# A change to a kernel

A Trainium2 kernel in raw Bass. Each change is traced through the code before it is run; then its result is given, and at the end why.

## The inputs

From the reference program:

~~~python
D_MODEL = 1024
BATCH = 1
SEQ = 256
DEPTH = 1
CHUNK = 64
D_CONV = D_MODEL
CONV_WIDTH = 31
SSM_EXPAND = 2
D_INNER = SSM_EXPAND * D_MODEL
HEAD_DIM = 64
N_SSM_HEADS = D_INNER // HEAD_DIM
D_STATE = 128
N_GROUPS = 4
SSM_CONV_WIDTH = 4
D_XBC = D_INNER + 2 * N_GROUPS * D_STATE
D_FF = ((8 * D_MODEL // 3 + 255) // 256) * 256
IN_COLS = 2 * D_CONV + D_INNER + D_XBC + N_SSM_HEADS + 2 * D_MODEL
NORM_EPS = 1e-6
LN_EPS = 1e-5
DEPTH_2 = 2
N_MIXERS = 2
A_HEADS = 8
A_DK = 128
A_DV = 128
A_CONV = 5
A_W = A_HEADS * A_DK
A_VW = A_HEADS * A_DV
A_CONV_CH = 2 * A_W + A_VW
A_IN = 2 * A_W + 2 * A_VW + 4 * A_HEADS
B_HEADS = 4
B_DK = 128
B_DV = 256
B_RANK = 16
B_TAU = 16.0
B_KW = B_HEADS * B_DK
B_VW = B_HEADS * B_DV
B_IN = 2 * B_KW + 2 * B_VW + 2 * B_RANK
D_FF_2 = 4 * D_MODEL
DEEPNORM_ALPHA = (2 * DEPTH_2) ** 0.25
DEEPNORM_BETA = (8 * DEPTH_2) ** -0.25
RMS_EPS = 1e-6
N_A_LAYERS = (DEPTH_2 + 1) // 2
N_B_LAYERS = DEPTH_2 // 2
F32 = jnp.float32
def setup_inputs(seed=0):
    out = dict(first_inputs(seed))
    for name, value in second_inputs(seed + 1).items():
        if name != "x":
            out[name + "_2"] = value
    return out
def setup_inputs(seed=0):
    import zlib
    import numpy as np
    out = dict(_drawn_inputs(seed))
    spreads = {}
    factors = {'b_ada_mix': 5.066,
     'conv_dw_b': 8.0,
     'conv_ln_w': 3.951,
     'conv_ln_b': 8.0,
     'ssm_conv_b': 8.0,
     'd_skip': 8.0,
     'ssm_norm_w': 2.867,
     'b_ada_ffn': 4.08,
     'a_norm_g_2': 8.0,
     'b_gate_b_2': 5.967,
     'b_norm_g_2': 8.0}
    for name, (base, spread) in spreads.items():
        noise = np.random.default_rng([zlib.crc32(name.encode()), seed]).standard_normal(out[name].shape)
        drawn = base * np.exp(spread * noise) if base else spread * noise
        out[name] = __import__('jax').numpy.asarray(drawn.astype(out[name].dtype))
    for name, factor in factors.items():
        out[name] = (out[name] * factor).astype(out[name].dtype)
    return out
~~~

## The kernel

This version passes the check below. Parts that the changes do not touch are left out, as marked.

~~~python
import math
from contextlib import ExitStack
import concourse.bass as bass
from concourse import mybir
F32 = mybir.dt.float32
F32R = mybir.dt.float32r
I32 = mybir.dt.int32
ALU = mybir.AluOpType
ACT = mybir.ActivationFunctionType
P = 128
T = 256
NT = T // P
D = 1024
DT = D // P
KT = 8
# ... lines 16 to 33 left out
class Chain:
# ... lines 35 to 42 left out
    def wait(self, back=0):
# ... lines 44 to 47 left out
    def done(self):
        assert self.n - self.start == self.per, (self.n - self.start, self.per)
        self.n, self.off = self.start + self.per * self.times, 0
class Section:
    def __init__(self, name, src, nb, kts=(KT,), lo="vector"):
        self.name, self.src, self.nb, self.kts = name, src, nb, list(kts)
        self.lo = lo
        self.flat = False
        self.chunks = len(self.kts)
def program(nc, a, out):
    def cols(w, c0, kt=KT):
        v = w.rearrange("(k p) c -> p k c", p=P)
        return lambda b: v[:, 0:kt, ds(b * COLS + c0, COLS)]
# ... lines 61 to 66 left out
    OFF_Z, OFF_XBC = 2 * D, 2 * D + D_INNER
    OFF_DT = OFF_XBC + D_INNER + 2 * NG * P
    OFF_G = OFF_DT + NH
    A_QKV, A_Z = 3 * D, 3 * D
    A_BA = A_Z + D
    B_QK, B_V, B_R = D, D, 2 * D
    B_GL = 3 * D
    SECS = [
        Section("conv_b", cols(w_in, D), 4),
        Section("conv_a", cols(w_in, 0), 4),
        Section("xbc", cols(w_in, OFF_XBC), 12, lo="gpsimd"),
        Section("z", cols(w_in, OFF_Z), 8, lo="gpsimd"),
# ... lines 79 to 85 stand in the diff
        Section("a_z", cols(a_in, A_Z), 4, lo="gpsimd"),
        Section("a_out", cols(a["a_w_out_2"][0], 0), 4),
        Section("mlp1_0", cols(a["mlp_w1_2"][0], 0), 16),
        Section("mlp2_0", a["mlp_w2_2"][0], 16, (8, 8, 8, 8)),
        Section("b_qk", cols(b_in, 0), 4),
        Section("b_r", cols(b_in, B_R), 4),
        Section("b_v", cols(b_in, B_V), 4),
        Section("b_out", cols(a["b_w_out_2"][0], 0), 4),
        Section("mlp1_1", cols(a["mlp_w1_2"][1], 0), 16),
        Section("mlp2_1", a["mlp_w2_2"][1], 16, (8, 8, 8, 8)),
# ... lines 96 to 106 stand in the diff
    ADA_REST = [("w_ada_ffn", b) for b in range(8)] + [("w_ada_mix", b) for b in range(8, 12)] + \
        [("w_ada_ffn", b) for b in range(8, 12)]
    ADA_SIDE, ADA_RING = 16, 3
    order = [("ada", n) for n in range(4)]
    w = t = o = 0
    before = None
    for s in SECS:
        s.pos, s.ada = [], []
        s.g0, s.w0, s.t0, s.o0 = len(order), w, t, o
        s.ahead = before is not None and before.lo == s.lo
        if before:
            before.next = s
        for b in range(s.nb):
# ... lines 120 to 128 stand in the diff
    SEC["a_out"].ahead, SEC["a_z"].next = True, None
    for s in SECS:
# ... lines 131 to 137 stand in the diff
    for a_, b_ in zip(SECS, SECS[1:]):
        assert b_.flat or not any(a_.ada[-4:])
    def place(s, b, u):
        return s.pos[b] if s.flat else s.g0 + u
    def kt_of(s, u):
        return s.kts[u % s.chunks]
    def over_blocks(eng, s, body, chain=None, per=0):
        if s.flat:
            for b in range(s.nb):
                body(b, b % 4, b == s.nb - 1, b // 4)
            return
        turns = (s.nb - 1) // 4
# ... lines 150 to 157 left out
        for b in range(4 * turns, s.nb):
            body(b, b % 4, b == s.nb - 1, turns)
    with ExitStack() as ctx:
# ... lines 161 to 184 left out
        def small(name, n, dt=F32):
            ap = at(name, SM + small_at[0] / 256, [P, n], dt)
            small_at[0] += (n + 7) // 8 * 8
            assert small_at[0] <= 3 * 256
# ... lines 189 to 197 left out
        def ar(name, tile, shape, dt=F32):
            return at(name, AR + tile, shape, dt)
# ... lines 200 to 206 left out
        G = ar("G", 62, [P, 16, T])
        CB = ar("CB", 78, [P, NG, 3 * P])
        ADA2B = ar("ADA2B", 17, [P, D])
        DATH = ar("DATH", 21, [P, 2 * NH], F32R)
        DATL = ar("DATL", 21.25, [P, 2 * NH], F32R)
        NEG = ar("NEG", 94, [P, P])
        ADA2A = ar("ADA2A", 78, [P, 2 * D])
        ES = ar("ES", 84, [P, 4, 3 * P])
# ... lines 215 to 220 stand in the diff
        CIN = ar("CIN", 81, [DT, P])
        ADR = [ar(f"ADR{i}", (46, 54, 38)[i], [P, 2 * D]) for i in range(ADA_RING)]
        XIN = ar("XIN", 22, [P, NT, D])
        ADA = ar("ADA", 30, [P, 2 * D])
        MOD = ar("MOD", 95, [P, 48])
        NR = ar("NR", 96, [P, 2, T])
        WIDE = T + 2
        WB = at("WB", 101.75, [P, 8])
        GHI, GLO = {}, {}
# ... lines 230 to 245 left out
        acc_free = sem("acc_free")
        vchain, gchain = sem("vchain"), sem("gchain")
        par_in, x_in, dt_in = sem("par_in"), sem("x_in"), sem("dt_in")
        ada_in = [sem(f"ada_in{i}") for i in range(ADA_RING)]
# ... lines 250 to 260 left out
        n_xc, n_mean, n_sq, n_sum, n_std, n_t, n_hh, n_hl = (sem(f"norm_{k}") for k in
                                                   ("xc", "mean", "sq", "sum", "std", "t", "hh", "hl"))
# ... lines 263 to 268 left out
        def param(name, ap, n):
            prow[name] = sum(r[1] for r in rows)
            rows.append((ap, n))
# ... lines 272 to 290 left out
        NPAR = sum(n for _, n in rows)
        NPT = -(-NPAR // P)
        assert NPT <= 6
# ... lines 294 to 296 left out
        for ap, n in rows:
            done = 0
            while done < n:
                m = min(n - done, P - (r0 + done) % P)
                pieces.append((ap[done:done + m, :], (r0 + done) % P, (r0 + done) // P, m))
# ... lines 302 to 305 left out
        def ada_src(name, b):
            w = a[name][0].rearrange("(k p) c -> p k c", p=P)
            if b < 8:
                return w[:, b, 0:2 * D]
            return w[:, 2 * (b - 8):2 * (b - 8) + 2, 2 * D:3 * D]
        @block.sync
        def _(sp):
            def slot_free(gb, w):
                if not isinstance(gb, int):
                    sp.wait_ge(raw_used, 2 * (w - 3))
                elif gb >= 4:
                    kind, n = order[gb - 4]
                    if kind == "w":
                        sp.wait_ge(raw_used, 2 * (n + 1))
                    else:
                        sp.wait_ge(ada_used, n + 1)
            def load_ada(n):
                name, b = (ADA_FIRST + ADA_REST)[n]
                if 4 <= n < ADA_SIDE:
                    if n >= 4 + ADA_RING:
# ... lines 326 to 340 stand in the diff
                dst = raw[:, gb % 4].rearrange("p k c -> p (k c)")
                if b >= 8:
                    dst = dst.rearrange("p (k c) -> p k c", k=2)
                sp.dma_start(dst, ada_src(name, b)).then_inc(landed[gb % 4], 16)
            for n in range(4):
                load_ada(n)
            sp.dma_start(XIN[:], a["x"][0].rearrange("(t p) d -> p t d", p=P)).then_inc(x_in, 16)
            for n in range(4, 7):
                load_ada(n)
            sp.dma_start(dtb[:, 0:NH], bcast(a["dt_bias"][0], NH)).then_inc(dt_in, 16)
            sp.dma_start(dtb[:, NH:], bcast(a["a_log"][0], NH)).then_inc(dt_in, 16)
            sp.dma_start(dsk[:, 0:NH], bcast(a["d_skip"][0], NH)).then_inc(dt_in, 16)
            sp.dma_start(gab[:, 0:16], bcast(a["a_dt_bias_2"][0].rearrange("d h -> (d h)"), 16)).then_inc(dt_in, 16)
            sp.dma_start(gab[:, 16:32], bcast(a["a_alog_2"][0].rearrange("d h -> (d h)"), 16)).then_inc(dt_in, 16)
            load_ada(7)
            def load(s, b, u, j):
                slot = place(s, b, u) % 4
                slot_free(s.pos[b] if s.flat else b + s.g0, b + s.w0)
                k = kt_of(s, u)
                if s.name == "ffn_in":
                    src = s.src(2 * j + u // 2, u % 2)
                elif s.chunks == 1:
                    src = s.src(b)
                else:
                    pair = 2 * j + u // 2 if s.chunks == 2 else j
# ... lines 366 to 374 stand in the diff
                load(s, b, u, j)
                if not s.flat:
                    return
                w = s.w0 + b
                if 2 <= w < 10:
                    load_ada(8 + w - 2)
                if w in SIDES:
                    w_, src, off, done = SIDES[w]
                    sp.dma_start(w_[:], src.rearrange("(k p) c -> p k c", p=P)[:, :, off:off + NH]).then_inc(done, 16)
            SIDES = {3: (ws1, w_in, OFF_DT, dt_in), 6: (ws2, a_in, A_BA, x_in), 8: (ws3, b_in, B_GL, x_in)}
            for n, s in enumerate(SECS):
                over_blocks(sp, s, lambda b, u, last, j, s=s: with_sides(s, b, u, j))
            sp.wait_ge(out_sem, 16 * 2)
        def landed_wait(eng, s, b, u):
            gb = place(s, b, u)
            eng.wait_ge(landed[gb % 4], 16 * (gb // 4 + 1) + (0 if s.flat else 4 * (b - u)))
# ... lines 391 to 407 left out
        def split_section(eng, split, s, evac, chain=None, per=0, extra=None, mid=None):
# ... lines 409 to 415 left out
            def body(b, u, last, j):
                for h in range(2):
                    if s.name in NORM_OF and b in (0, 2):
                        continue
                    if split and s.name in NORM_OF and b == 1:
# ... lines 421 to 437 left out
        def out_slot(s, u, h, j=0):
            if s.name == "g":
                return h
            if s.chunks == 1:
                return (s.o0 + 2 * u + h) % 4
            if s.chunks == 2:
                return (s.o0 + u // 2 * 2 + h) % 4
            return (s.o0 + h + (2 * j if s.flat else 0)) % 4
        def pe_first(pe, s, rhs, ready, b, u, j):
            hi_part, lo_part = ready
            both = s.name not in NORM_OF
            for h in range(2):
# ... lines 450 to 453 left out
                else:
                    pe.wait_ge(acc_free, 2 * b + s.o0 + h + 1)
# ... lines 456 to 464 left out
                        pe.matmul(acc[:, q, 0:T], wlo[:, slot, i], rhs(i)[0], start=False, stop=False)
            for h in range(2):
                slot, q = (s.t0 + 2 * u + h) % 4, out_slot(s, u, h)
                for i in range(KT):
                    if h == 0:
                        lo_part(i)
# ... lines 471 to 477 stand in the diff
                block_(b, u, last, j)
                if after:
                    after(b)
            over_blocks(pe, s, body)
        def pe_block(pe, s, rhs, free=None, ready=None):
            def body(b, u, last, j, only=(0, 1)):
                k = kt_of(s, u)
                if s.name in NORM_OF and b < 2:
                    if b:
                        pe_early(pe, NORM_OF[s.name])
                    return
                if ready and b == (2 if s.name in NORM_OF else 0):
                    pe_first(pe, s, rhs, ready, b, u, j)
                    return
                k0 = sum(s.kts[:u % s.chunks])
                first, final = u % s.chunks == 0, (u + 1) % s.chunks == 0
                for h in only:
# ... lines 495 to 498 left out
                    if first:
                        if free:
                            free(b, u, h, j)
                        elif s.name == "g":
                            pe.wait_ge(acc_free, 2 * b + s.o0 + h + 3)
                        elif s.chunks == 1:
                            pe.wait_ge(acc_free, 2 * b + s.o0 + h + 1)
                        elif s.chunks == 2:
                            pe.wait_ge(acc_free, 4 * j + s.o0 + u // 2 * 2 + h + 1)
                        else:
                            pe.wait_ge(acc_free, 2 * j + s.o0 + h + (1 if s.flat else 3))
# ... lines 510 to 526 left out
        def hidrhs(k):
# ... lines 528 to 533 left out
        for n, (name, mean, src) in enumerate(norm_list):
            NORM[name] = (n, mean, sum(m for _, m, _ in norm_list[:n]), src)
# ... lines 536 to 541 left out
        RANK = {name: i for i, name in enumerate(EARLY)}
        BEFORE = {"ffn": "w_out", "final": "ffn_down", "ln1_0": "a_out", "ln2_0": "mlp2_0", "ln1_1": "b_out",
                  "ln2_1": "mlp2_1"}
        NORM_BEFORE = {BEFORE[name]: name for name in EARLY}
        def src_ready(eng, name, k):
# ... lines 547 to 550 left out
            else:
                eng.wait_ge(acc_free, SEC[BEFORE[name]].o0 + 4 + k + 1)
        def keep_busy(pe, n):
            for _ in range(n):
# ... lines 555 to 580 left out
        def pe_early(pe, name):
            n, mean, nm, src = NORM[name]
            s, g, hi, lo, w = SEC[EARLY[name]], 8 * RANK[name], GHI[name], GLO[name], width(name)
            o0 = SEC[BEFORE[name]].o0 + 4
# ... lines 585 to 591 left out
            def with_lo(tile, ks):
                i, slot, q = tile
                for k in ks:
                    pe.wait_ge(g_lo, g + k + 1)
                    m = pe.matmul(acc[:, q, 0:w], whi[:, slot, k], lo[:, k, 0:w], start=False, stop=k == 7)
                return m
            def open_(tile):
                i = tile[0]
                pe.wait_ge(hi_ready, s.t0 + i + 1)
                pe.wait_ge(acc_free, s.o0 + i + 1)
# ... lines 602 to 604 left out
            if mean:
                for k in (6, 7):
                    pe.wait_ge(acc_free, o0 + k + 1)
# ... lines 608 to 636 left out
        def act_shift(act, name):
            act.wait_ge(n_mean, MEANS_SHIFT[name])
            act.activation(NR[:, 0], pm[:, 0, 0:T], ACT.Copy, scale=-ALPHA / D).then_inc(n_std, 1)
# ... lines 640 to 655 left out
        def act_first(act, name, ks):
            n, g = NORM[name][0], 8 * RANK[name]
            o0 = SEC[BEFORE[name]].o0 + 4
            for k in ks:
                act.wait_ge(acc_free, o0 + k + 1)
# ... lines 661 to 665 left out
        def early_act(act, name):
            n, mean = NORM[name][0], NORM[name][1]
            last = SEC[BEFORE[name]].nb - 1
            e = SEC[EARLY[name]]
            def more(b):
                if not isinstance(b, int):
# ... lines 672 to 703 left out
        def early_dve(v, c, name):
            e, last = SEC[EARLY[name]], SEC[BEFORE[name]].nb - 1
            o0 = SEC[BEFORE[name]].o0 + 4
            n, mean = NORM[name][0], NORM[name][1]
            def add(dst, x, y):
                c.link(v.tensor_tensor(dst, x, y, ALU.add))
# ... lines 710 to 712 left out
            def more(b):
                if not isinstance(b, int):
                    return
                if is_long(name):
                    if b == last - 3 and mean:
                        v.wait_ge(acc_free, o0 + 6)
# ... lines 719 to 729 left out
                else:
# ... lines 731 to 734 left out
                    if b == 1 and mean:
                        v.wait_ge(acc_free, o0 + 4)
                        add(XP[:, 0:2], X[:, 0:2], X[:, 2:4])
                        add(XP[:, 0], XP[:, 0], XP[:, 1])
                    elif b == 2:
                        if mean:
                            v.wait_ge(acc_free, o0 + 6)
# ... lines 742 to 777 left out
        def evac_ready(eng, s, b, h):
            if s.name in NORM_OF and b < 2:
                eng.wait_ge(scaled, 4 * RANK[NORM_OF[s.name]] + 2 * b + h + 1)
            else:
                tile_done(eng, s, b, h)
        def evac_bias(s, b, u, h):
            if s.name in NORM_OF and b < 2:
                return WB[:, 4 * b + 2 * h + 1:4 * b + 2 * h + 2]
            return 0.0
        def norm_act(act, name, shift, dst=None, between=None):
# ... lines 788 to 797 left out
            if name in EARLY:
                x, size = (NR[:, 1], 1) if mean else (pm[:, 1, 0:T], D)
# ... lines 800 to 810 left out
            else:
                act.wait_ge(n_sum, n + 1)
                inv_sqrt(act, NR[:, 1], pm[:, 1, 0:T], D, 1 if mean else 0, n_std)
            if between:
                between()
            for k in range(DT):
# ... lines 817 to 821 left out
                else:
                    d_ = (HH if dst is None else dst)[:, k]
# ... lines 824 to 827 left out
        def inv_sqrt(act, dst, x, size, eps, done):
            act.activation(dst, x, ACT.Ln, bias=sc[:, eps:eps + 1], scale=1.0 / size).then_inc(ln_ok, 1)
            ln_count[0] += 1
            act.wait_ge(ln_ok, ln_count[0])
            act.activation(dst, dst, ACT.Exp, scale=-0.5).then_inc(done, 1)
        ln_count = [0]
        def norm_dve(v, c, name, scale, shift, between=None, first=None):
# ... lines 835 to 842 left out
            if mean:
                v.wait_ge(n_mean, MEANS[name])
                if e:
                    c.link(v.tensor_scalar(NR[:, 0], pm[:, 0, 0:T], -1.0 / D, None, ALU.mult))
                    c.link(v.scalar_tensor_tensor(NR[:, 1], pm[:, 0, 0:T], -1.0 / D, NR[:, 0], ALU.mult, ALU.mult))
                    split_lo(v, e, 1, 1, 1)
                    v.wait_ge(n_sum, n + 1)
                    v.scalar_tensor_tensor(NR[:, 1], pm[:, 1, 0:T], 1.0 / D, NR[:, 1], ALU.mult, ALU.subtract)                     .then_inc(n_xc, 1)
                for k in range(DT):
                    v.scalar_tensor_tensor(src[:, k], pm[:, 0, 0:T], -1.0 / D, src[:, k], ALU.mult, ALU.add)\
# ... lines 853 to 881 left out
        def norm_pool(pool, name, shift, dst):
# ... lines 883 to 885 left out
            for k in range(DT):
                pool.wait_ge(n_t, 8 * n + k + 1)
                if name in ("ln1_0", "ln2_0"):
                    pool.tensor_scalar(dst[:, k], SQ[name][:, k], shift(k), ALPHA, ALU.add, ALU.mult).then_inc(full_ok, 1)
                else:
                    pool.tensor_scalar(dst[:, k], SQ[name][:, k], shift(k) if shift else 0.0, None, ALU.add)\
# ... lines 892 to 902 left out
        VT = ar("VT", 32, [P, NT, D])
# ... lines 904 to 929 left out
        VT2 = ar("VT2", 8, [P, NT, D])
# ... lines 931 to 943 left out
        XOUT = ar("XOUT", 0, [P, NT, D])
# ... lines 945 to 951 left out
        dat_ok, cum_p, lnd_ok, bias_ok, cg_ok, sgate_ok = (sem(k) for k in (
            "dat_ok", "cum_p", "lnd_ok", "bias_ok", "cg_ok", "sgate_ok"))
# ... lines 954 to 957 left out
        hid_lo = sem("hid_lo")
        mask2 = sem("mask2")
        yz_ok, hid_ok = sem("yz_ok"), sem("hid_ok")
# ... lines 961 to 982 left out
        XA, ab_, nb = small("XA", 32), small("ab_", 16), small("nb", 16)
        EV = {"xbc": 0, "ffn_in": 24, "a_qkv": 46, "mlp1_0": 70, "mlp1_1": 102}
# ... lines 985 to 991 left out
        def alternate(t_, b, lo=0, n=4 * P):
            v = t_[:, 0, lo:lo + 1]
# ... lines 994 to 996 left out
        def across(u, i, lo, step, n):
            v = bank(u, i)[:, lo:lo + 1]
# ... lines 999 to 1001 left out
        def ffn_in_pe(pe):
            s = SEC["ffn_in"]
            def free(b, u, h, j):
# ... lines 1005 to 1007 left out
                else:
                    pe.wait_ge(acc_free, 4 * m + s.o0 + 2 * h + 2)
# ... lines 1010 to 1016 left out
            pe_section(pe, s, hrhs, free=free, after=rest_sums3, ready=(lambda k: pe.wait_ge(n_hh, 8 * HN["ffn"] + k + 1),
                                                                lambda k: pe.wait_ge(n_hl, 8 * HN["ffn"] + k + 1)))
        @block.gpsimd
        def _(pool):
# ... lines 1021 to 1024 left out
            pool.nop().then_inc(masks, 1)
# ... lines 1026 to 1038 left out
            pool.nop().then_inc(masks, 1)
# ... lines 1040 to 1046 left out
            lo_section(SEC["xbc"])
# ... lines 1048 to 1064 left out
            pool.nop().then_inc(mask2, 1)
# ... lines 1066 to 1069 left out
            for b in range(3, s.nb):
                for h in range(2):
                    split_lo(pool, s, b, b % 4, h)
            for h in range(2):
                split_lo(pool, SEC["a_z"], 0, 0, h)
            lo_section(SEC["a_z"])
# ... lines 1076 to 1095 left out
            def sums_to(dst, lv, d):
                b = 1 << lv
                n_ = P // (2 * b)
                c.link(pool.memset(dst.bitcast(F32), 1.0))
                left, right = (dst.rearrange("p (n t b) -> p n t b", t=2, b=b)[:, :, side] for side in range(2))
# ... lines 1101 to 1111 left out
            pool.nop().then_inc(gz, 1)
# ... lines 1113 to 1118 left out
            pool.nop().then_inc(w_ok, 1)
# ... lines 1120 to 1123 left out
        def _(act):
# ... lines 1125 to 1143 left out
            def conv_b(b, u, h, j):
                tile_done(act, SEC["conv_b"], b, h)
                act.activation(G[:, ds(2 * b + h, 1)], acc[:, out_slot(SEC["conv_b"], u, h), 0:T], ACT.Sigmoid)\
# ... lines 1147 to 1161 left out
            split_section(act, split_hi, SEC["conv_a"], None, extra=a_more)
            def conv_first(s, dst, w, bias):
                def evac(b, u, h, j):
                    tile_done(act, s, b, h)
                    act.activation(dst[:, ds(2 * b + h, 1)], acc[:, out_slot(s, u, h), 0:T], ACT.Identity,
# ... lines 1167 to 1173 left out
            split_section(act, split_hi, SEC["xbc"], conv_first(SEC["xbc"], XBC, ("ssm_conv_w", 3 * 24), "ssm_conv_b"),
                          extra=xbc_more)
            def table_evac(s, dst, func):
                def evac(b, u, h, j):
                    tile_done(act, s, b, h)
                    act.activation(dst[:, ds(2 * b + h, 1)], acc[:, out_slot(s, u, h), 0:T], func)\
                       .then_inc(acc_free, 1)
                return evac
            def xbc_silu(quad):
                act.wait_ge(acc_free, SEC["xbc"].o0 + 4 + 4 * quad + 4)
# ... lines 1184 to 1191 left out
            def z_more(b):
                if b == 1:
                    act.wait_ge(acc_free, SEC["xbc"].o0 + 24 + 4)
# ... lines 1195 to 1216 left out
            def gate_raw(q):
                s = SEC["g"]
                tile_done(act, s, q // 2, q % 2)
                act.activation(G[:, q], acc[:, out_slot(s, q // 2 % 4, q % 2), 0:T], ACT.Copy).then_inc(acc_free, 1)
# ... lines 1221 to 1233 left out
            for q in range(16):
# ... lines 1235 to 1252 left out
                elif q == 12:
                    act.wait_ge(n_sum, NORM["conv"][0] + 1)
                    inv_sqrt(act, pm[:, 3, T:], pm[:, 3, 0:T], D, 1, n_std)
# ... lines 1256 to 1263 left out
            def conv_more(b):
                if b == 0:
                    y_square(3)
                    act.activation(G[:, 0:8], G[:, 0:8], ACT.Sigmoid).then_inc(cg_ok, 1)
                    act.preload_act_table_set("natural_log_exp_and_others")
                elif b == 1:
                    act.wait_ge(ysum, 1)
                    inv_sqrt(act, NR4[:], pm[:, 0:2].rearrange("p b (g t) -> p (b g) t", g=2), D_INNER // NG, 0, ystd)
                elif b == 2:
                    act.wait_ge(w_used, SEC["conv_out"].t0 + 4)
                    for k in range(16):
# ... lines 1275 to 1283 stand in the diff
                        act.activation(UH[:, i], H[:, i], ACT.Copy).then_inc(u_hi, 1)
            split_section(act, split_hi, SEC["ssm_out"], None, extra=merged_hi)
            for i in (6, 7):
                act.wait_ge(mg_ok, i + 1)
                act.activation(UH[:, i], H[:, i], ACT.Copy).then_inc(u_hi, 1)
            act.wait_ge(mod_ok, 1)
            split_section(act, split_hi, SEC["w_out"], None, extra=early_act(act, "ffn"))
            norm_act(act, "ffn", mod_col(24))
            def ffn_gate(b, u, h, j):
                if u % 2 == 0:
                    evac_ready(act, SEC["ffn_in"], b, h)
                    q = (u // 2) * 2 + h
                    act.wait_ge(acc_free, 2 * b + SEC["ffn_in"].o0 + 2 * h - 2)
# ... lines 1297 to 1302 left out
            split_section(act, split_hi, SEC["ffn_down"], None, extra=early_act(act, "final"))
# ... lines 1304 to 1309 left out
            def qkv_silu(b):
                act.wait_ge(acc_free, SEC["a_qkv"].o0 + 4 + 2 * b + 2)
                act.activation(QKV[:, 2 * b:2 * b + 2], QKV[:, 2 * b:2 * b + 2], ACT.Silu).then_inc(qkv_ok, 2)
            def qkv_more(b):
                if b == 1:
                    act.activation(X[:], SQX[:], ACT.Copy, scale=ALPHA).then_inc(full_ok, 8)
                elif b == 2:
                    act.wait_ge(ba_p, 1)
                    act.activation(bet[:], pm[:, 2, 0:2 * NH].rearrange("p (t c) -> p t c", t=NT)[:, :, 0:16],
                                   ACT.Sigmoid).then_inc(bet_ok, 1)
# ... lines 1320 to 1332 left out
            def sq_qk(dst, i):
                act.wait_ge(qkv_ok, 8 * i + 8)
                act.activation(dst[:], QKV[:, 8 * i:8 * i + 8], ACT.Square).then_inc(qk_sq, 1)
# ... lines 1336 to 1355 left out
            split_section(act, split_hi, SEC["a_z"], table_evac(SEC["a_z"], ZA, ACT.Silu), extra=z_more)
# ... lines 1357 to 1426 left out
            def mlp(k):
                s = SEC[f"mlp1_{k}"]
                def relu(b, u, h, j):
                    q = (2 * u + h) % 4
                    evac_ready(act, s, b, h)
                    act.wait_ge(hid_lo, 2 * b + 32 * k + h + 1)
                    act.activation(TMP[:, q], acc[:, out_slot(s, u, h), 0:T], ACT.Relu, bias=evac_bias(s, b, u, h))\
                       .then_inc(acc_free, 1)
                    act.wait_ge(acc_free, 2 * b + s.o0 + h + 5)
# ... lines 1436 to 1442 left out
                split_section(act, split_hi, SEC[f"mlp2_{k}"], None, extra=None if k else early_act(act, "ln2_0"))
# ... lines 1444 to 1483 left out
            split_section(act, split_hi, SEC["b_r"], table_evac(SEC["b_r"], RG, ACT.Copy), extra=r_more)
            act.preload_act_table_set("silu_and_others")
            act.wait_ge(acc_free, SEC["b_r"].o0 + 4 + 8)
# ... lines 1487 to 1533 left out
        def _(v):
            c = Chain(v, vchain)
            v.sem_inc(hid_lo, 4)
# ... lines 1537 to 1540 left out
            def ada_step(dst, src, k, first, free):
                if first:
                    ins = v.tensor_scalar(dst, src, cs[:, k:k + 1], None, ALU.mult)
                else:
                    ins = v.scalar_tensor_tensor(dst, src, cs[:, k:k + 1], dst, ALU.mult, ALU.add)
# ... lines 1546 to 1549 left out
            for n, (name, b) in enumerate(ADA_FIRST):
# ... lines 1551 to 1553 left out
                else:
                    v.wait_ge(ada_in[(n - 4) % ADA_RING], 16 * ((n - 4) // ADA_RING + 1))
# ... lines 1556 to 1560 left out
            for half in range(2):
                cols_ = slice(half * D, half * D + D)
# ... lines 1563 to 1572 left out
            c.link(v.scalar_tensor_tensor(MOD[:, 8:16], MOD[:, 8:16], 1.0, pc("norm_mix_w", 0, 8), ALU.add, ALU.mult))
            v.nop().then_inc(mod0_ok, 1)
            norm_dve(v, c, "mix", mod_col(8), mod_col(0), lambda: split_lo(v, SEC["conv_b"], 0, 0, 1))
            def ada_rest(n):
                name, b = ADA_REST[n]
                n8 = n + len(ADA_FIRST)
                v.wait_ge(ada_used, n8)
# ... lines 1580 to 1588 stand in the diff
                    r = raw[:, gb % 4].rearrange("p k c -> p (k c)")
                if b < 8:
                    ada_step(ADA2A[:], r, b, b == 0, True)
                else:
                    dst = ADA2B[:] if name == "w_ada_mix" else ADAG[:]
                    ada_step(dst, r[:, 0:D], 2 * (b - 8), b == 8, False)
                    ada_step(dst, r[:, D:], 2 * (b - 8) + 1, False, True)
# ... lines 1596 to 1598 left out
            def b_more(b):
                for n in SEC["conv_b"].ada[b]:
                    ada_rest(n - 8)
# ... lines 1602 to 1604 left out
            def conv_a(b, u, h, j):
                tile_done(v, SEC["conv_a"], b, h)
                v.tensor_tensor(UP[:, ds(2 * b + h, 1), CW - 1:], acc[:, out_slot(SEC["conv_a"], u, h), 0:T],
                                G[:, ds(2 * b + h, 1)], ALU.mult).then_inc(acc_free, 1)
# ... lines 1609 to 1621 left out
            def magnitude(n):
                x = series(n, 0)
                c.link(v.scalar_tensor_tensor(series(n, 1), x, -1.0, x, ALU.mult, ALU.max))
                v.nop().then_inc(sp_x, 1)
# ... lines 1626 to 1634 left out
            def log_decays():
# ... lines 1636 to 1646 left out
                v.nop().then_inc(dat_ok, 1)
            def a_more(b):
                if b == 0:
                    steps()
                if b < 3:
                    ada_rest(SEC["conv_a"].ada[b + 1][0] - 8)
            ada_rest(SEC["conv_a"].ada[0][0] - 8)
            v.wait_ge(acc_free, 8 + 4)
            split_section(v, split_lo, SEC["conv_a"], conv_a, extra=a_more)
# ... lines 1656 to 1658 left out
            v.nop().then_inc(rest_part, 1)
            TAPS = [(i, w_) for tiles in ((0, 1, 2, 3), (4, 5), (6, 7)) for w_ in range(CW) for i in tiles]
            tapped, sums, late = {}, {}, []
            def taps(n):
                for _ in range(min(n, len(TAPS))):
                    i, w_ = TAPS.pop(0)
                    src, at_ = UP[:, i, w_:w_ + T], slice(i % 2 * T, i % 2 * T + T)
                    sum_ = acc[:, 2, at_] if late else pm[:, i // 2 % 2, at_]
                    wt = pc("conv_dw_w", i + w_ * DT)
                    if w_ == 0:
                        v.wait_ge(acc_free, SEC["conv_a"].o0 + 4 + i + 1)
                        if i >= 4:
                            c.wait(c.n - tapped[i - (2 if i > 5 else 4)])
                        c.tick(v.tensor_scalar(sum_, src, wt, pc("conv_dw_b", i), ALU.mult, ALU.add))
                    else:
                        c.wait(c.n - tapped[i])
                        c.tick(v.scalar_tensor_tensor(ACC[:, i] if w_ == CW - 1 else sum_, src, wt, sums.get(i, sum_),
                                                      ALU.mult, ALU.add))
                    tapped[i], sums[i] = c.n, sum_
            def conv_rest(s, dst, w, shifts):
                def evac(b, u, h, j):
# ... lines 1680 to 1682 left out
                    for n, (tap, sh) in enumerate(shifts):
                        o0_, o1 = (sh, T) if sh > 0 else (0, T + sh)
                        d_ = dst[:, ds(i, 1), o0_:o1]
                        x_ = q[:, o0_ - sh:o1 - sh]
                        ins = v.scalar_tensor_tensor(d_, x_, pc(w, i + 24 * tap), d_, ALU.mult, ALU.add)
                        if n == len(shifts) - 1:
                            ins.then_inc(acc_free, 1)
                        else:
                            c.tick(ins)
                            at_ = c.n
                            taps(1)
                            c.wait(c.n - at_)
                return evac
            def xbc_more(b):
                taps(2)
                if b == 3:
                    v.wait_ge(cum_p, 1)
                    v.wait_ge(lnd_ok, 1)
                    v.tensor_tensor(cum[:], dtt[:], pm[:, 2, 0:2 * NH], ALU.subtract).then_inc(bias_ok, 1)
                    v.wait_ge(rest_sum, 1)
                    c.link(v.tensor_tensor(MOD[:, 24:40], pm[:, 3, 0:16], pc("b_ada_ffn", 0, 16), ALU.add))
                    c.link(v.scalar_tensor_tensor(MOD[:, 32:40], MOD[:, 32:40], 1.0, pc("norm_ffn_w", 0, 8), ALU.add,
                                                  ALU.mult))
# ... lines 1706 to 1712 stand in the diff
            c.wait()
            v.nop().then_inc(pm_free, 1)
            def by_scores(q):
                v.wait_ge(e_ok, 2 * q + 2)
                if q > 1:
                    v.wait_ge(y_p, 2 * q - 2)
# ... lines 1719 to 1728 left out
            for q in range(16):
# ... lines 1730 to 1732 left out
                if TAPS:
                    taps(8)
                    if not TAPS:
                        c.wait()
                        v.nop().then_inc(conv_ok, 1)
                if q == 10:
                    v.wait_ge(n_mean, 1)
                    for k in range(DT):
                        v.scalar_tensor_tensor(ACC[:, k], pm[:, 3, 0:T], -1.0 / D, ACC[:, k], ALU.mult, ALU.add)\
# ... lines 1742 to 1755 left out
            assert not TAPS
            def conv_out(b, u, h, j):
# ... lines 1758 to 1761 left out
                v.tensor_tensor(H[:, i], acc[:, out_slot(SEC["conv_out"], u, h), 0:T], G[:, i], ALU.mult)\
# ... lines 1763 to 1780 left out
            def ssm_out(b, u, h, j):
                s = SEC["ssm_out"]
                tile_done(v, s, b, h)
                i = 4 * j + 2 * (u // 2) + h
                gt = G[:, 8 + i]
                if i == 0:
                    v.wait_ge(sgate_ok, 1)
                v.tensor_tensor(gt, acc[:, out_slot(s, u, h), 0:T], gt, ALU.mult).then_inc(acc_free, 1)
                v.wait_ge(acc_free, s.o0 + 4 + i + 1)
                v.tensor_tensor(H[:, i], H[:, i], gt, ALU.add).then_inc(mg_ok, 1)
            def merged_lo(i):
# ... lines 1792 to 1799 stand in the diff
                elif b == 6:
                    v.wait_ge(rest_sum, 2)
                    c.link(v.tensor_tensor(MOD[:, 16:24], pm[:, 3, 0:8], pc("b_ada_mix", 16, 8), ALU.add))
                    v.nop().then_inc(mod1_ok, 1)
                if b % 2 and b > 1:
                    merged_lo(b - 3)
                    merged_lo(b - 2)
            v.wait_ge(acc_free, SEC["ssm_out"].o0 + 4)
            split_section(v, split_lo, SEC["ssm_out"], ssm_out, extra=ssm_more)
            merged_lo(6)
            merged_lo(7)
            def residual(s, scale):
                def evac(b, u, h, j):
# ... lines 1813 to 1815 left out
                    if scale is None and s.name != "mlp2_1":
# ... lines 1817 to 1823 left out
            split_section(v, split_lo, SEC["w_out"], residual(SEC["w_out"], 16), **early_dve(v, c, "ffn"))
            norm_dve(v, c, "ffn", mod_col(32), mod_col(24))
            def ffn_up(b, u, h, j):
                s = SEC["ffn_in"]
                if u % 2 == 1:
# ... lines 1829 to 1837 left out
                        v.tensor_tensor(TMQ[:, q], acc[:, out_slot(s, u, h), 0:T], TMP[:, q], ALU.mult)\
                         .then_inc(acc_free, 2)
                    v.wait_ge(acc_free, 8 * j + s.o0 + 4 * (u // 2) + 2 * h + 6)
                    c.link(v.tensor_copy(HIDH[:, ds(pair2, 1)], TMQ[:, q]))
                    c.tick(v.tensor_tensor(HIDL[:, ds(pair2, 1)], TMQ[:, q],
                                           HIDH[:, ds(pair2, 1)].bitcast(F32), ALU.subtract))
                    c.wait()
# ... lines 1845 to 1850 stand in the diff
                elif b == 20:
                    v.wait_ge(rest_sum, 3)
                    c.link(v.tensor_tensor(MOD[:, 40:48], pm[:, 3, 0:8], pc("b_ada_ffn", 16, 8), ALU.add))
                    v.nop().then_inc(mod3_ok, 1)
            split_section(v, split_lo, SEC["ffn_in"], ffn_up, extra=ffn_more)
            v.nop().then_inc(hid_ok, 1)
            small_lo(1, ws2)
            split_section(v, split_lo, SEC["ffn_down"], residual(SEC["ffn_down"], 40), **early_dve(v, c, "final"))
# ... lines 1859 to 1866 left out
            def gates():
# ... lines 1868 to 1878 left out
                v.nop().then_inc(ab_in, 1)
# ... lines 1880 to 1911 left out
            c.link(v.tensor_scalar(nb[:], XA[:, 16:32], -1.0, None, ALU.mult))
            for i in range(2):
                q8 = QKV[:, 8 * i:8 * i + 8]
                v.wait_ge(qk_std, i + 1)
                flat = "p k t -> p (k t)"
                c.link(v.scalar_tensor_tensor(q8.rearrange(flat), q8.rearrange(flat), P ** -0.5 if i == 0 else 1.0,
                                              (KSQ if i else SQX)[:].rearrange(flat), ALU.mult, ALU.mult))
# ... lines 1919 to 1921 left out
            v.nop().then_inc(qkn_ok, 1)
# ... lines 1923 to 1956 left out
            for g in range(2):
                for u in range(2):
# ... lines 1959 to 1965 left out
                    for dst, e in ((DF, EF), (DB, EG)):
                        ins = v.tensor_tensor(dst[u][:].rearrange("p (a b) c -> p a b c", a=2),
# ... lines 1968 to 2004 left out
                for u in range(2):
                    l = 2 * g + u
                    v.wait_ge(r_p, l + 1)
                    for hh, h in enumerate(heads(l)):
                        v.scalar_tensor_tensor(RH[u][:, 2 * hh], bank(u, 0)[:, hh * T:hh * T + P], nb[:, h:h + 1],
                                               VT[:, 1, h * P:h * P + P], ALU.mult, ALU.add)
                        ins = v.scalar_tensor_tensor(RH[u][:, 2 * hh + 1], bank(u, 0)[:, hh * T + P:hh * T + T],
                                                     nb[:, 8 + h:9 + h], VT[:, 0, h * P:h * P + P], ALU.mult, ALU.add)
# ... lines 2013 to 2031 left out
            def mlp(k):
                s = SEC[f"mlp1_{k}"]
                def lo(b, u, h, j):
# ... lines 2035 to 2038 left out
                    v.tensor_tensor(HIDL[:, ds(i, 1)], TMQ[:, q], HIDH[:, ds(i, 1)].bitcast(F32), ALU.subtract)\
                     .then_inc(hid_lo, 1)
                split_section(v, split_lo, s, lo, c, 8)
                s2 = SEC[f"mlp2_{k}"]
# ... lines 2043 to 2061 left out
            split_section(v, split_lo, SEC["b_r"], None, extra=r_more)
# ... lines 2063 to 2145 left out
        def _(pe):
# ... lines 2147 to 2169 left out
            for _ in range(6):
# ... lines 2171 to 2177 left out
            pe_section(pe, SEC["conv_b"], hrhs, ready=h_parts("mix"))
# ... lines 2179 to 2188 left out
            pe_section(pe, SEC["conv_a"], hrhs)
# ... lines 2190 to 2195 left out
            pe_section(pe, SEC["xbc"], hrhs, after=xbc_more)
# ... lines 2197 to 2217 left out
            pe_section(pe, SEC["z"], hrhs, after=z_more)
# ... lines 2219 to 2255 left out
            pe.wait_ge(acc_free, SEC["g"].o0 + 4)
# ... lines 2257 to 2285 left out
            pe_section(pe, SEC["conv_out"], urhs, ready=(lambda k: pe.wait_ge(u_hi, k + 1),
                                                         lambda k: pe.wait_ge(u_lo, k + 1)), after=y_sums)
# ... lines 2288 to 2291 left out
                elif b == 5:
                    pe.wait_ge(rest_part, 2)
                    ada_sums(8, ADA2B, rest_sum)
            pe_section(pe, SEC["ssm_out"], yrhs, after=rest_sums)
            pe_section(pe, SEC["w_out"], urhs, ready=(lambda k: pe.wait_ge(u_hi, 8 + k + 1),
                                                      lambda k: pe.wait_ge(u_lo, 8 + k + 1)))
# ... lines 2298 to 2304 stand in the diff
                    pe_shift(pe, "final")
            pe_section(pe, SEC["a_qkv"], hrhs, ready=h_parts("final"), after=gates)
            pe.wait_ge(gl_l, 8)
            pe.wait_ge(bet_ok, 1)
            pe.wait_ge(ab_in, 1)
            pe.wait_ge(gm_l, 8)
# ... lines 2311 to 2340 left out
            pe_section(pe, SEC["a_z"], hrhs, after=rows)
# ... lines 2342 to 2348 left out
            pe.wait_ge(acc_free, SEC["a_out"].o0 + 4)
# ... lines 2350 to 2456 left out
                    m.then_inc(go_p, 1)
                for u in range(2):
                    head_sums(2 * g + u, u)
            pe_section(pe, SEC["a_out"], hrhs, ready=h_parts("gdn"))
            def mlp(k):
                def centre(b):
# ... lines 2463 to 2470 stand in the diff
            def gate_logits(b):
                if b == 2:
                    pe_shift(pe, "ln2_0")
                    pe.wait_ge(wsl_ok, 3)
                    for k in range(DT):
                        pe.matmul(pm[0:NH, 3, 0:T], WSH[2][:, k], HH[:, k], start=k == 0, stop=False)
# ... lines 2477 to 2486 left out
            pe_section(pe, SEC["b_qk"], hrhs, ready=h_parts("ln2_0"), after=gate_logits)
            pe_section(pe, SEC["b_r"], hrhs)
            def value_tile(b, tk):
                s = SEC["b_v"]
                if tk == 0:
                    pe.wait_ge(hi_ready, 2 * b + s.t0 + 2)
                    pe.wait_ge(raw_used, 2 * (b + s.w0) + 2)
                    if b > 1:
                        pe.wait_ge(acc_free, 2 * b + s.o0 + 4)
# ... lines 2496 to 2526 left out
            def values(h):
                pe.wait_ge(s_ok, 9 * h + 9)
                pe.wait_ge(acc_free, SEC["b_v"].o0 + 4 + 2 * h + 2)
# ... lines 2530 to 2544 left out
            pe.wait_ge(acc_free, SEC["b_v"].o0 + 4)
# ... lines 2546 to 2548 left out
            pe.wait_ge(acc_free, SEC["b_v"].o0 + 4 + 2)
# ... lines 2550 to 2568 left out
            pe_section(pe, SEC["b_out"], hrhs, ready=h_parts("gla"))
# ... lines 2570 to 2577 left out
_INS = ["x", "c", "w_ada_mix", "b_ada_mix", "norm_mix_w", "w_in", "conv_dw_w", "conv_dw_b", "conv_ln_w",
        "conv_ln_b", "w_conv_out", "ssm_conv_w", "ssm_conv_b", "dt_bias", "a_log", "d_skip", "ssm_norm_w",
        "w_ssm_out", "w_out", "w_ada_ffn", "b_ada_ffn", "norm_ffn_w", "w_ffn_in", "w_ffn_down", "final_norm_w",
        "a_w_in_2", "a_conv_2", "a_alog_2", "a_dt_bias_2", "a_norm_g_2", "a_w_out_2", "b_w_in_2", "b_gate_w2_2",
        "b_gate_b_2", "b_norm_g_2", "b_w_out_2", "ln1_g_2", "ln1_b_2", "mlp_w1_2", "mlp_w2_2", "ln2_g_2", "ln2_b_2"]
def kernel(**inputs):
# ... lines 2584 to 2592 left out
    out = nc.dram_tensor("out_x", (1, T, D), F32, kind="ExternalOutput").ap()
    program(nc, args, out)
    return _run(nc, [arrays], core_ids=[0]).results[0]["out_x"]
~~~

## The check

Each version is built for the chip and then run in the instruction-level simulator with its race detector on. The run must end, and the outputs must be finite and agree with the reference within bounds. A version can fail by a data race, a semaphore race, a deadlock, NaN or inf, wrong values, a read of memory that it has not written, or a refusal by the build. The simulator fills memory that was never written with NaN and refuses most reads of bytes that still belong to an earlier tile. The race detector takes semaphore waits and drains, with what follows from them, as order. Queue order serves between TensorE's matmuls and transposes, except in the row-tile case below; on another engine it does not order a compute instruction's write after an earlier compute instruction's read, whatever the distance. It also counts as data races, when nothing orders them, two engines on one PSUM bank and 32-partition quadrant, reads included; two matmuls from different row tiles of one tiling mode into one bank and quadrant; and two Pool instructions in which different Q7 cores both read or both write the same 16 partitions, the cores being counted from each operand's start partition. A wait on an engine's compute instruction covers its earlier compute instructions. Most reads of SBUF or PSUM bytes last written under another tensor's name are refused, padding included.

## Change 1, to the kernel above

~~~diff
--- before.py
+++ after.py
@@ -79,7 +79,7 @@
         Section("g", cols(w_in, OFF_G), 8, lo="gpsimd"),
         Section("conv_out", cols(a["w_conv_out"][0], 0), 4),
         Section("ssm_out", a["w_ssm_out"][0], 8, (8, 8)),
-        Section("w_out", cols(a["w_out"][0], 0), 4, lo="gpsimd"),
+        Section("w_out", cols(a["w_out"][0], 0), 4),
         Section("ffn_in", pairs(a["w_ffn_in"][0], 0, D_FF), 22),
         Section("ffn_down", a["w_ffn_down"][0], 16, FF_CHUNKS),
         Section("a_qkv", cols(a_in, 0), 12, lo="gpsimd"),
@@ -96,11 +96,11 @@
     ]
     SEC = {s.name: s for s in SECS}
     for k in ("conv_b", "conv_a", "xbc", "z", "g", "conv_out", "ssm_out", "w_out", "ffn_in", "ffn_down", "a_qkv", "mlp1_0",
-              "mlp2_0", "mlp1_1"):
+              "mlp2_0", "mlp1_1", "mlp2_1"):
         SEC[k].flat = True
     EARLY = {"ffn": "ffn_in", "final": "a_qkv", "ln1_0": "mlp1_0", "ln2_0": "b_qk", "ln1_1": "mlp1_1"}
     NORM_OF = {s: n for n, s in EARLY.items()}
-    ADA_PLAN = {"ssm_out": (0, 1, 1, 1, 1, 0, 0, 0)}
+    MIX_LOAD = {("xbc", 4): 16, ("xbc", 6): 17, ("z", 6): 18, ("z", 7): 19}
     FFN_LOAD = {1: 20, 7: 21, 9: 22, 13: 23}
     FFN_USE = {3: 20, 9: 21, 11: 22, 15: 23}
     ADA_FIRST = [("w_ada_mix", b) for b in range(8)]
@@ -120,9 +120,6 @@
             s.pos.append(len(order))
             order.append(("w", w + b))
             s.ada.append([])
-            for _ in range(ADA_PLAN.get(s.name, (0,) * s.nb)[b]):
-                s.ada[b].append(ADA_SIDE - 4 + sum(k == "ada" for k, _ in order))
-                order.append(("ada", s.ada[b][-1]))
         w, t, o = w + s.nb, t + 2 * s.nb, o + 2 * s.nb // s.chunks
         before = s
     before.next = None
@@ -131,7 +128,7 @@
         s.hi_ahead = True
         s.lo_done = s.ahead or s.name in ("conv_b", "conv_out", "ffn_in")
     ADA_AT = {n: i for i, (k, n) in enumerate(order) if k == "ada"}
-    assert len(ADA_AT) - 4 + ADA_SIDE + len(FFN_LOAD) == len(ADA_FIRST) + len(ADA_REST)
+    assert ADA_SIDE + len(MIX_LOAD) + len(FFN_LOAD) == len(ADA_FIRST) + len(ADA_REST)
     for i in range(4):
         SEC["conv_b"].ada[i].append(8 + i)
         SEC["conv_a"].ada[i].append(12 + i)
@@ -215,6 +212,7 @@
         CT = ar("CT", 38, [P, DT, T])
         ADAG = ar("ADAG", 85, [P, D])
         ADG = [ar("ADG0", 54, [P, 2 * D]), ar("ADG1", 22, [P, 2 * D])]
+        ADM = [ar("ADM0", 62, [P, 2 * D]), ar("ADM1", 70, [P, 2 * D])]
         XT = at("XT", 72, [P, 2, NT, 512])
         YH = at("YH", 80, [P, 16, T], F32R)
         PRW = ar("PRW", 78, [P, 6, P])
@@ -326,15 +324,19 @@
                         sp.wait_ge(ada_used, n - ADA_RING + 1)
                     sp.dma_start(ADR[(n - 4) % ADA_RING][:], ada_src(name, b)).then_inc(ada_in[(n - 4) % ADA_RING], 16)
                     return
-                if n >= 20:
-                    if n == 20:
+                if n >= ADA_SIDE:
+                    if n == 16:
+                        sp.wait_ge(acc_free, SEC["conv_a"].o0 + 4 + 8)
+                    elif n == 17:
+                        pass
+                    elif n == 20:
                         sp.wait_ge(w_used, SEC["w_out"].t0 + 4)
                     elif n == 21:
                         sp.wait_ge(w_used, SEC["ffn_in"].t0 + 4 + 4)
                     else:
                         sp.wait_ge(ada_used, n - 1)
-                    sp.dma_start(ADG[n % 2][:].rearrange("p (k c) -> p k c", k=2), ada_src(name, b))\
-                      .then_inc(ada_in[n % 2], 16)
+                    dst = (ADG if n >= 20 else ADM)[n % 2]
+                    sp.dma_start(dst[:].rearrange("p (k c) -> p k c", k=2), ada_src(name, b)).then_inc(ada_in[n % 2], 16)
                     return
                 gb = ADA_AT[n]
                 slot_free(gb, None)
@@ -366,9 +368,8 @@
                     k0 = sum(s.kts[:u % s.chunks])
                     src = s.src.rearrange("(k p) c -> p k c", p=P)[:, k0:k0 + k, ds(pair * COLS, COLS)]
                 sp.dma_start(raw[:, slot, 0:k, :], src).then_inc(landed[slot], 16)
-                for n in s.ada[b] if s.flat else ():
-                    if n >= ADA_SIDE:
-                        load_ada(n)
+                if isinstance(b, int) and (s.name, b) in MIX_LOAD:
+                    load_ada(MIX_LOAD[s.name, b])
                 if s.name == "ffn_in" and b in FFN_LOAD:
                     load_ada(FFN_LOAD[b])
             def with_sides(s, b, u, j):
@@ -471,7 +472,7 @@
                     m = pe.matmul(acc[:, q, 0:T], whi[:, slot, i], rhs(i)[1], start=False, stop=i == KT - 1)
                 m.then_inc(w_used, 1)
         def pe_section(pe, s, rhs, free=None, ready=None, after=None):
-            if s.name not in NORM_OF:
+            if s.name not in NORM_OF and s.name not in ("conv_a", "xbc", "z", "ssm_out", "w_out", "a_z", "b_r"):
                 pe.wait_ge(acc_free, s.o0 + 4)
             block_ = pe_block(pe, s, rhs, free, ready)
             def body(b, u, last, j):
@@ -1275,9 +1276,10 @@
                         if k % 4 == 0:
                             act.wait_ge(yn, k // 4 + 1)
                         act.activation(YH[:, k], XBC[:, k], ACT.Copy, scale=pc("ssm_norm_w", k)).then_inc(yhi, 1)
-                    act.activation(G[:, 8:16], G[:, 8:16], ACT.Sigmoid).then_inc(sgate_ok, 1)
             split_section(act, split_hi, SEC["conv_out"], None, extra=conv_more)
             def merged_hi(b):
+                if b == 0:
+                    act.activation(G[:, 8:16], G[:, 8:16], ACT.Sigmoid).then_inc(sgate_ok, 1)
                 if b % 2 and b > 1:
                     for i in (b - 3, b - 2):
                         act.wait_ge(mg_ok, i + 1)
@@ -1580,9 +1582,9 @@
                 if n8 < ADA_SIDE:
                     v.wait_ge(ada_in[(n8 - 4) % ADA_RING], 16 * ((n8 - 4) // ADA_RING + 1))
                     r = ADR[(n8 - 4) % ADA_RING][:]
-                elif n8 >= 20:
-                    v.wait_ge(ada_in[n8 % 2], 16 * (4 + (n8 - 20) // 2 + 1))
-                    r = ADG[n8 % 2][:]
+                elif n8 >= ADA_SIDE:
+                    v.wait_ge(ada_in[n8 % 2], 16 * (4 + (n8 - ADA_SIDE) // 2 + 1))
+                    r = (ADG if n8 >= 20 else ADM)[n8 % 2][:]
                 else:
                     gb = ADA_AT[n8]
                     v.wait_ge(landed[gb % 4], 16 * (gb // 4 + 1))
@@ -1706,7 +1708,9 @@
                     v.nop().then_inc(mod_ok, 1)
             split_section(v, None, SEC["xbc"], conv_rest(SEC["xbc"], XBC, "ssm_conv_w", [(2, 1), (1, 2), (0, 3)]),
                           extra=xbc_more)
-            taps(96)
+            for n8 in range(ADA_SIDE, 20):
+                ada_rest(n8 - 8)
+                taps(24)
             v.wait_ge(acc_free, SEC["g"].o0 + 4)
             late.append(True)
             taps(2)
@@ -1792,8 +1796,6 @@
                 v.wait_ge(u_hi, 8 + i + 1)
                 v.tensor_tensor(UL[:, i], H[:, i], UH[:, i].bitcast(F32), ALU.subtract).then_inc(u_lo, 1)
             def ssm_more(b):
-                for n in SEC["ssm_out"].ada[b]:
-                    ada_rest(n - 8)
                 if b == 4:
                     v.wait_ge(ada_used, 8 + 12)
                     v.nop().then_inc(rest_part, 1)
@@ -1845,6 +1847,8 @@
             def ffn_more(b):
                 if b in FFN_USE:
                     ada_rest(FFN_USE[b] - 8)
+                if b == 19:
+                    v.nop().then_inc(hid_ok, 1)
                 if b == 16:
                     v.wait_ge(ada_used, 8 + 16)
                     v.nop().then_inc(rest_part, 1)
@@ -2298,7 +2302,10 @@
             ffn_in_pe(pe)
             pe.wait_ge(hid_ok, 1)
             pe.wait_ge(mod3_ok, 1)
-            pe_section(pe, SEC["ffn_down"], hidrhs)
+            def last_hidden(b):
+                if b == 2:
+                    pe.wait_ge(hid_ok, 2)
+            pe_section(pe, SEC["ffn_down"], hidrhs, after=last_hidden)
             def gates(b):
                 if b == 2:
                     small_tok(1, ba_p)
@@ -2463,8 +2470,11 @@
                     if b == 2 and k == 0:
                         pe_shift(pe, "ln1_0")
                 pe_section(pe, SEC[f"mlp1_{k}"], hrhs, ready=h_parts(f"ln1_{k}"), after=centre)
-                pe.wait_ge(hid_lo, 32 * k + 32 + 4)
-                pe_section(pe, SEC[f"mlp2_{k}"], hidrhs)
+                def last_hidden(b):
+                    if b == 2:
+                        pe.wait_ge(hid_lo, 32 * k + 32 + 4)
+                pe.wait_ge(hid_lo, 32 * k + 24 + 4)
+                pe_section(pe, SEC[f"mlp2_{k}"], hidrhs, after=last_hidden)
                 if k:
                     norm_pe(pe, "ln2_1")
             mlp(0)
~~~

### Trace

1. Hunks in order.
 - `w_out` loses `lo="gpsimd"`: `ahead` and `lo_done` for `w_out` and `ffn_in`.
 - `mlp2_1` becomes flat. `ADA_PLAN` goes and `MIX_LOAD` comes: ring `order`, `landed`, `raw_used`.
 - The assertion on the ada count changes.
 - `ADM0`, `ADM1` at AR+62 and AR+70, 8 KiB each.
 - `load_ada` n 16..19 goes to `ADM` on `ada_in[n % 2]`. The load sites move to xbc 4, xbc 6, z 6, z 7.
 - `pe_section` drops the `acc_free >= s.o0 + 4` wait for seven sections.
 - The sigmoid of `G[:, 8:16]` moves to block 0 of ssm_out.
 - Vector's `ada_rest` 16..19 moves after xbc, mixed with `taps(24)`, and leaves `ssm_more`.
 - `hid_ok` gets a first increment at b == 19, and ffn_down waits for 2 after block 2.
 - The mlp2 sections start at 24 hidden tiles and wait for 32 after block 2.

2. Counts. The assertion reads 16 + 4 + 4 = 24 against 8 + 8 + 4 + 4 = 24, and holds. `ADA_AT` keeps only n 0..3. Every later ring entry is a weight, so `slot_free` at gb looks up a "w" entry and waits `2 * (n + 1)`. The assertion on `ada[-4:]` before a non-flat section still holds, since only conv_b and conv_a have entries. Indices close.

3. `ada_in`. Loads 4..15 put four increments of 16 on each of three semaphores, 64 each. Load 16 takes semaphore 0 to 80, 17 takes 1 to 80, 18 takes 0 to 96, 19 takes 1 to 96, 20 takes 0 to 112. The wait `16 * (4 + (n8 - 16) // 2 + 1)` gives 80, 80, 96, 96, 112. Can two DMAs on one semaphore be in flight together? Load 18 waits `ada_used >= 17`, after Vector waited for 80. Load 16 waits for all of conv_a, whose last evacuation follows `a_more(2)`, which consumed n = 15. Load 17 sits behind it on sp, after the same wait. Load 20 waits on `w_used` of w_out, far behind n = 18. Closed.

4. `ADM` bytes. `G` is 16 tiles at AR+62..78, so `ADM0` is G[0:8] and `ADM1` is G[8:16]. The last reads of G before them are conv_a's multiplications, which raise `acc_free` to `conv_a.o0 + 4 + 8`; load 16 waits for exactly that. The next writer of G is `gate_raw`. Does it follow Vector's reads of ADM? g's weights are issued after load 19, which waits `ada_used >= 18`, so n = 16 and 17 are behind it. For n = 18 and 19 the printed link is Vector's `pm_free`, which comes after the four `ada_rest` calls and `c.wait()`. Where TensorE and Act meet `pm_free` relative to the first gate tile is left out. An open risk, not a shown fault.

5. `ADA2B` at 17..21 is now written during z and read by `ada_sums(8, ADA2B, rest_sum)` in ssm_out b == 5. `DATH` and `DATL` begin at 21, `XIN` at 22; what else owns 17..21 in between is left out, except that no printed tensor does in that phase. The first step, b == 8, is a plain `tensor_scalar` write. `rest_part` still waits `ada_used >= 20`. Vector's order of the chain is kept by `v.wait_ge(ada_used, n8)`.

6. Deadlock over these loads? sp holds at z block 6 until n = 16 is consumed. Vector reaches that after xbc, whose weights are all issued before. At z 7 sp needs n = 17 consumed, which needs only load 17 at xbc 6. `ada_rest(18)` then finds load 18 issued. No cycle. TAPS has 8 * 31 = 248 entries, and four `taps(24)` equal the old `taps(96)`.

7. Dropped `acc_free` waits. Each tile's own wait remains: `2 * b + s.o0 + h + 1` for one-chunk sections. For conv_a tile 0 (o0 = 8) it is 9, thus initial 4 plus five evacuations, covering tile 4 in the same slot. That guards the slot only if increments come in tile order. conv_b is evacuated by Act, conv_a by Vector, but Vector has `v.wait_ge(acc_free, 8 + 4)` before its section. Closed. xbc is Vector after Vector. ssm_out and w_out are Vector after Vector, ssm_out with its own printed wait. ssm_out's two-chunk wait `4 * j + s.o0 + u // 2 * 2 + h + 1` gives o0 + 1 for tile 0, right.

8. z is Act after Vector. z tile 0 waits z.o0 + 1, so xbc tiles 21..23 may be pending. `table_evac` has only `tile_done`. Is Act held until Vector finishes? `z_more` waits `xbc.o0 + 24 + 4` at b == 1, but `extra` runs after that block's evacuation: `early_dve` at b == 1 waits for tiles 2 and 3, which Vector itself frees in block 1. So this wait is too late for z blocks 0 and 1. `xbc_silu(5)` would wait the same value; whether it or a plain wait stands before z is left out. If absent, TensorE's wait for z.o0 + 2 could be met by either engine. a_z has the same question: `qkv_silu(11)` would wait for all of a_qkv, and its call site is left out. This is the riskiest place, undecided by printed lines.

9. `w_out` lo. Vector already ran `split_section(v, split_lo, SEC["w_out"], ...)`; now its block 0 is split ahead at ssm_out's end, as `lo_done` then says. `ffn_in` was already `lo_done`, and an ahead section in `NORM_OF` exists already (mlp1_0 after a_out). TensorE waits on tile semaphores. The helper's body is left out; no conflict shows.

10. Sigmoid move. Vector's `ssm_out` evacuation of i == 0 waits `sgate_ok`, in block 1 (two chunks). Act issues it after its block 0 split, needing nothing from Vector's evacuation. `ACT.Sigmoid` needs another table, and the Trainium skill says loads are placed by the compiler back end. Closed.

11. `hid_ok`. `ffn_more(19)` runs after up block 19, so 2 * 10 = 20 hidden tiles are done. The nop is sequencer-only, but the `c.wait()` behind each `HIDL` subtraction precedes it. ffn_down has nb 16 for 4 column blocks, thus four chunks over 22 tiles; chunks 0..2 must stay within 20, that is the last at least 2. `FF_CHUNKS` is left out, and any even split such as 6, 6, 5, 5 fits. `after(b)` follows block 2 and precedes block 3, where TensorE waits for 2. Both increments are Vector's, in order.

12. mlp2. `hid_lo` starts at 4 and gains 1 per tile. The wait 32k + 28 means 24 tiles of this mlp; blocks 0, 1, 2 read k 0..23. Block 3 reads 24..31 after 32k + 36. `HIDH` is read by each subtraction, so it is written before. `acc_free >= s.o0 + 4` is kept here. Closed.

13. `mlp2_1` flat: `out_slot` takes `o0 + h + 2j`, and the TensorE wait becomes `2 * j + o0 + h + 1`, the pair `mlp2_0` uses. `norm_pe` for ln2_1 goes by counts, unaffected. Python integers replace registers. Closed.

14. Weighing. No printed line gives a certain fault. The possible ones are z's early evacuation against pending xbc evacuations (a semaphore race, with a PSUM race behind it) and `gate_raw` over `ADM`. For conv_a and ssm_out the evacuating engine visibly holds the entry wait, which makes a matching one for z plausible. Of the new accesses, `ADM0` over `G` is the riskiest; its entry closes with `sp.wait_ge(acc_free, SEC["conv_a"].o0 + 4 + 8)`, its exit rests on `pm_free`. The forecast is a narrow pass.

Verdict before the run: it passes the check (chance of passing: 60 in 100).

### Result

The version failed with a semaphore race.

~~~text
SemaphoreRace: Activation (I-1715) increments semaphore 108:acc_free from 44 to 45 and is not ordered after PE (I-9346)'s wait for it >= 42, which can be met by DVE (I-4566) (incremented it to 42) and also by this update: on hardware the wait may pass after either.
~~~

## Trying a fix

Step 8 found this: TensorE's wait for 42 is z.o0 + 2 with z.o0 = 40, counting Vector's xbc evacuations, and Activation's 44 to 45 is z's first `table_evac`. Only Activation lacks an entry wait; `a_z` and `b_r` share that helper and need the same order.

~~~diff
--- before.py
+++ after.py
@@ -1177,4 +1177,6 @@
             def table_evac(s, dst, func):
                 def evac(b, u, h, j):
+                    if b == 0 and h == 0:
+                        act.wait_ge(acc_free, s.o0 + 4)
                     tile_done(act, s, b, h)
                     act.activation(dst[:, ds(2 * b + h, 1)], acc[:, out_slot(s, u, h), 0:T], func)\
~~~

For z the new wait is 44, which Vector reaches without any z evacuation; Activation's increment to 45 then follows every increment that TensorE's wait counted. TensorE may still start z early. The old TensorE entry wait imposed the same order on the evacuations, so a new deadlock is unlikely. The exit of `ADM1` towards `gate_raw`, and the evacuation of `b_qk`, rest partly on left-out lines; a second fault there is the main risk. Chance of passing: 77 in 100.

The patched version passed the check.

The run confirms the wait in `table_evac`; the patched version was not run on a chip. It cures the fault and gives up the overlap of z's first evacuation with xbc's last ones. "Only Activation lacks an entry wait" is too broad: none is printed before Vector's w_out, which follows Vector's own increments. That `a_z` and `b_r` need the added wait is a guess: the evacuations of a_qkv and b_qk and the call site of `qkv_silu` are left out.

## Why change 1 failed

An increment that a wait did not count is safe when ordered after that wait or after the increments it counted; z's first had neither order. Before the change, `pe.wait_ge(acc_free, s.o0 + 4)` put all xbc evacuations ahead of z's first matmul, and so of its evacuation. On a chip, xbc tile 21 and z tile 1 share slot 1, so an early pass could let TensorE overwrite a bank still being read, a collision in the Trainium skill's PSUM page.

The trace in hindsight. Step 8 found the place and the pair of engines, then left it undecided on whether a left-out wait holds Act, and step 14 called a hold "plausible" from conv_a and ssm_out. Nothing supported carrying it over: the wait at b == 1 in `z_more` would be redundant if Act had already waited for the same count. Such a hold would have been enough, as the patched version shows.

Step 7 was right to close conv_a on `v.wait_ge(acc_free, 8 + 4)`: that wait orders Vector's increments after the ones that TensorE's waits counted, and the patched version passes with conv_a still in the tuple.

The `gate_raw` over `ADM` risk of step 4 stands on lines that the patched version keeps, and it raised no objection there.

Step 2 is inexact for conv_b's four weights: there `order[gb - 4]` is an "ada" entry, so `slot_free` waits on `ada_used`. The fault does not turn on this.

To carry over. When a change removes the entry wait on a counter shared by consecutive sections, compare the engine that increments it in each. Where they differ, check, for each wait that counts the old engine's increments, that the new engine's increments are ordered after that wait or after the increments it counts, and do not assume an unseen wait.
